# A change to a kernel

A Trainium2 kernel in Tile. Each change is traced through the code before it is run; then its result is given, and at the end why.

## The inputs

From the reference program:

~~~python
D_MODEL = 1024
BATCH = 1
SEQ = 512
DEPTH = 1
PLE_DIM = 256
MIX_WIDTH = D_MODEL
ATTN_WIDTH = MIX_WIDTH // 2
SGU_WIDTH = MIX_WIDTH - ATTN_WIDTH
HEAD_DIM = 64
N_ATTN_HEADS = ATTN_WIDTH // HEAD_DIM
N_SGU_GROUPS = 4
SGU_GROUP_DIM = SGU_WIDTH // N_SGU_GROUPS
SGU_CHUNK = 128
DILATION_PAIRS = ((128, 1), (512, 4), (2048, 16))
QBLK = 128
D_FF = ((8 * D_MODEL + 3 * 256 - 1) // (3 * 256)) * 256
PROJ_COLS = 3 * ATTN_WIDTH + 2 * SGU_WIDTH
EPS = 1e-6
NEG = -1e30
DEPTH_2 = 2
N_MIXERS = 2
N_A_LAYERS = (DEPTH_2 + 1) // 2
N_B_LAYERS = DEPTH_2 // 2
Q_BLOCK = 128
SB_HEADS = 16
SB_HEAD_DIM = D_MODEL // SB_HEADS
DSA_HEADS = 16
DSA_LATENT = 128
DSA_V_DIM = D_MODEL // DSA_HEADS
IDX_HEADS = 8
IDX_DIM = 64
TOPK_MAX = 256
DSA_IN = DSA_HEADS * DSA_LATENT + DSA_LATENT + IDX_HEADS * IDX_DIM + IDX_DIM + IDX_HEADS
NUM_BUCKETS = 32
MAX_DISTANCE = 128
FFN_DIM = 2816
CONV_W = 3
RMS_EPS = 1e-6
NEG_2 = -1e30
_drawn_inputs = setup_inputs
def setup_inputs(seed=0):
    out = dict(first_inputs(seed))
    for name, value in second_inputs(seed + 1).items():
        if name != "x":
            out[name + "_2"] = value
    return out
def setup_inputs(seed=0):
    import zlib
    import numpy as np
    out = dict(_drawn_inputs(seed))
    spreads = {}
    factors = {'sgu_ln_g': 3.478,
     'sgu_ln_b': 6.822,
     'b_pe_gate': 8.0,
     'ada_b_2': 6.372,
     'norm_mix_2': 6.356,
     'norm_ffn_2': 4.896,
     'dsa_q_norm_2': 8.0,
     'dsa_k_norm_2': 8.0,
     'rel_bias_2': 5.067,
     'ffn_conv_b_2': 8.0}
    for name, (base, spread) in spreads.items():
        noise = np.random.default_rng([zlib.crc32(name.encode()), seed]).standard_normal(out[name].shape)
        drawn = base * np.exp(spread * noise) if base else spread * noise
        out[name] = __import__('jax').numpy.asarray(drawn.astype(out[name].dtype))
    for name, factor in factors.items():
        out[name] = (out[name] * factor).astype(out[name].dtype)
    return out
~~~

## The kernel

This version passes the check below. Parts that the changes do not touch are left out, as marked.

~~~python
import math
from contextlib import ExitStack
import concourse.bass as bass
import concourse.tile as tile
from concourse import mybir
F32 = mybir.dt.float32
F32R = mybir.dt.float32r
BF16 = mybir.dt.bfloat16
AF = mybir.ActivationFunctionType
ALU = mybir.AluOpType
PSUM = bass.MemoryType.PSUM
P = 128
S = 512
NB = S // P
D = 1024
KD = D // P
DFF = 2816
KF = DFF // P
EPS = 1e-6
NEG = -1e30
SENT = -3.0e38
TOPK = 128
AH, SBH, DH, IH = 8, 16, 16, 8
UNIT = 1024
BANKS = {"mm": 3, "sc": 2, "po": 1}
COLS = {}
# ... lines 27 to 36 left out
NCOLS = _n
def t5_buckets():
    out = []
    for n in range(S):
        if n < 16:
            out.append(n)
        else:
            v = 16 + int(math.log(n / 16) / math.log(128 / 16) * 16)
            out.append(min(v, 31))
    return out
class K:
    def __init__(self, tc, a, stop=99):
        self.tc, self.nc, self.a, self.stop = tc, tc.nc, a, stop
        self.n = 0
        self.turn = 0
        self.last = None
    def t(self, pool, shape, dt=F32, tag="t", bufs=None):
        self.n += 1
        return pool.tile(list(shape), dt, name=f"{tag}_{self.n}", tag=tag, bufs=bufs)
    def order(self, on):
        self.last = [] if on else None
    def queue(self, ins):
        if self.last is not None:
            for before in self.last:
                self.tc.add_manual_dep(ins.ins, before.ins.name,
                                       mybir.DependencyInfo(mybir.DependencyClass.NoSync, mybir.DependencyReason.DATA),
                                       reason="issue order")
            self.last = [ins]
    def matmul(self, *args, **kw):
        self.queue(self.nc.tensor.matmul(*args, **kw))
    def transpose(self, *args):
        self.queue(self.nc.tensor.transpose(*args))
    def unit(self, src, widths=(512, 512), eng=None):
        nc = self.nc
        n = sum(widths)
        raw = self.t(self.wp, [P, UNIT], F32, "raw", bufs=4)
        nc.sync.dma_start(raw[:, :n], src[:, :n])
        out, c = [], 0
        for w in widths:
            hi = self.t(self.wp, [P, 512], F32R, "whi", bufs=7)
            lo = self.t(self.wp, [P, 512], F32R, "wlo", bufs=7)
            nc.scalar.copy(hi[:, :w], raw[:, c:c + w])
            (eng or nc.vector).tensor_sub(lo[:, :w], raw[:, c:c + w], hi[:, :w].bitcast(F32))
            out.append((hi, lo))
            c += w
        return out
    def mm3(self, out, wh, wl, xh, xl, start, stop):
        mm = self.matmul
        mm(out, wl, xh, start=start, stop=False)
        mm(out, wh, xh, start=False, stop=False)
        mm(out, wh, xl, start=False, stop=stop)
# ... lines 88 to 102 left out
    def slabs(self, pss, parts, xs, m=P, per=4, ks=None, n=None):
        for _ in self.slab_steps(pss, parts, xs, m, per, ks, n):
            pass
    def slab_steps(self, pss, parts, xs, m=P, per=4, ks=None, n=None):
        n = n or len(xs)
        pause = False
        for k in range(n) if ks is None else ks:
            xh, xl = xs[k]
            s = slice(k % per * m, k % per * m + m)
            for ps, w in zip(pss, parts):
                if pause:
                    yield
                pause = True
                hi, lo = w[k // per]
                self.mm3(ps, hi[:, s], lo[:, s], xh, xl, k == 0, k == n - 1)
    def tokmajor(self, pss, srcs, xs):
        for _ in self.tok_steps(pss, srcs, xs):
            pass
    def tok_steps(self, pss, srcs, xs):
        w = []
        for k in range(KD):
            xh, xl = xs(k) if callable(xs) else xs[k]
            if k % 2 == 0:
                w = self.unit(srcs[k // 2])
            hi, lo = w[k % 2]
            for tb in range(NB):
                ts = slice(tb * P, (tb + 1) * P)
                self.mm3(pss[tb], xh[:, ts], xl[:, ts], hi, lo, k == 0, k == KD - 1)
                if (k, tb) != (KD - 1, NB - 1):
                    yield
    def bank(self, tag):
        return self.t(self.pp, [P, S], F32, tag, bufs=BANKS[tag])
    def any_ps(self):
        self.turn = (self.turn + 1) % 5
        return self.bank("sc" if self.turn > 2 else "mm")
    def mm_ps(self):
        return self.bank("mm")
    def sc_ps(self):
        return self.bank("sc")
    def tr_ps(self):
        return self.t(self.pp, [P, 2, S], F32, "tt", bufs=1)[:, 0, :]
    def four(self):
        return [self.bank("mm"), self.bank("mm"), self.bank("mm"), self.bank("po")]
    def add_square(self, acc, src, pool=None, tag="acc", eng=None):
        if acc is None:
            return self.square(src, self.t(pool or self.sp, [P, S], F32, tag, bufs=1))
        (eng or self.nc.gpsimd).tensor_add(acc, acc, self.square(src))
        return acc
    def square(self, src, out=None):
        sq = self.t(self.sp, [P, S], F32, "sq", bufs=2) if out is None else out
        self.nc.scalar.activation(sq, src, AF.Square)
        return sq
# ... lines 155 to 170 left out
    def stats(self, src, ones, out=None):
        rc = self.norm_cols(src, ones)
        return rc, self.norm_rows(rc, out)
    def norm_cols(self, src, ones):
        nc = self.nc
        pc = self.tr_ps()
        for tb in range(NB):
            self.matmul(pc[:, tb:tb + 1], src[:, tb * P:(tb + 1) * P], ones[:, 0:1], start=True, stop=True)
        ms = self.t(self.sp, [P, NB], F32, "ms", bufs=2)
        nc.vector.tensor_scalar(ms, pc[:, :NB], EPS, None, op0=ALU.add)
        rc = self.t(self.sp, [P, NB], F32, "rc", bufs=3)
        nc.gpsimd.tensor_tensor(rc, ms, self.mhalf[:, :NB], op=ALU.pow)
        return rc
    def norm_rows(self, rc, out=None):
# ... lines 185 to 191 left out
        if out == "bc":
            R = self.t(self.cp, [P, D], F32, "bc", bufs=1)[:, :S]
        else:
            R = self.t(self.sp, [P, S], F32, "R", bufs=1) if out is None else out
        nc.vector.tensor_copy(R, pb)
        return R
    def split(self, src, i, kind="h", pool=None):
        pool = pool or self.xp
        hi = self.t(pool, [P, S], F32R, f"{kind}h{i}", bufs=1)
        lo = self.t(pool, [P, S], F32R, f"{kind}l{i}", bufs=1)
        self.nc.scalar.copy(hi, src)
        self.nc.vector.tensor_sub(lo, src, hi.bitcast(F32))
        return hi, lo
    def split_scaled(self, src, col, i, kind="h", pool=None):
        pool = pool or self.xp
        tags = (f"hl{2 * i}", f"hl{2 * i + 1}") if kind == "hl" else (f"{kind}h{i}", f"{kind}l{i}")
        hi, lo = (self.t(pool, [P, S], F32R, tag, bufs=1) for tag in tags)
        self.nc.scalar.activation(hi, src, AF.Copy, scale=col)
        self.nc.vector.scalar_tensor_tensor(lo, src, col, hi.bitcast(F32), op0=ALU.mult, op1=ALU.subtract)
        return hi, lo
    def col(self, name, i=0):
        c = COLS[name] + i
        return self.consts[:, c:c + 1]
    def build(self):
        tc, nc, a = self.tc, self.nc, self.a
        with ExitStack() as ctx:
            cp = ctx.enter_context(tc.tile_pool(name="const", bufs=1))
            self.wp = ctx.enter_context(tc.tile_pool(name="w", bufs=1))
            self.xp = ctx.enter_context(tc.tile_pool(name="x", bufs=1))
            self.sp = ctx.enter_context(tc.tile_pool(name="small", bufs=1))
            self.dp = ctx.enter_context(tc.tile_pool(name="dram", bufs=1, space=bass.MemoryType.DRAM))
            self.pp = ctx.enter_context(tc.tile_pool(name="banks", bufs=1, space=PSUM))
            self.cp = cp
            X = [self.t(self.xp, [P, S], F32, f"X{k}") for k in range(KD)]
# ... lines 226 to 245 left out
            self.c_row = self.dp.tile([1, D], F32, name="c_row", tag="c_row")
# ... lines 247 to 251 left out
            X, M, R = self.mixer_a(X)
# ... lines 253 to 270 left out
    def dump(self, X):
        for k in range(KD):
            self.nc.sync.dma_start(self.a["out"][:, k], X[k])
    def mixer_a(self, X):
        tc, nc, a = self.tc, self.nc, self.a
        xs = []
        def take(k):
            if k:
                nc.sync.dma_start(X[k], a["x"][:, k])
            xs.append(self.split_scaled(X[k], self.col("ln_pre_mix", k), k))
            return xs[k]
        with ExitStack() as ctx:
            mp = ctx.enter_context(tc.tile_pool(name="mixa", bufs=1))
            gctx = ctx.enter_context(ExitStack())
            pm2 = gctx.enter_context(tc.tile_pool(name="gate", bufs=1))
# ... lines 286 to 294 left out
            V = []
# ... lines 296 to 326 left out
            RB = self.t(pm2, [P, 4, P], F32, "RB")
# ... lines 328 to 353 left out
            at = ctx.enter_context(tc.tile_pool(name="atta", bufs=1))
# ... lines 355 to 357 left out
            def project(i, j):
                ps = self.mm_ps()
                yield from self.slab_steps([ps], [self.unit(w0[12 + 2 * i + j])], xs)
                if j == 0:
                    self.stack_q(qs[i % 2], ps, -0.125, R0)
                else:
                    ks[i] = self.stack_k(at, ps, R0)
            bias = {}
            def block(h, qb):
                if qb == 0:
                    bias[h] = self.t(at, [P, S], F32, "Bt", bufs=1)
                    nc.vector.scalar_tensor_tensor(bias[h], dist, 2.0 ** (-8.0 * (h + 1.0) / AH), base, op0=ALU.mult, op1=ALU.add)
                L = (qb + 1) * P
                ps = self.sc_ps()
                self.stacked(ps, qs[h // 2 % 2], ks[h // 2], h % 2, qb)
                sb = self.t(at, [P, S], F32, "sb", bufs=2)
                nm = self.t(at, [P, 1], F32, "nm", bufs=3)
                nc.vector.tensor_tensor_reduce(sb[:, :L], ps[:, :L], bias[h][:, S - L:], scale=1.0,
                                               scalar=3.0e38, op0=ALU.add, op1=ALU.min, accum_out=nm)
                return self.softmax(at, sb, nm, L, -1.0)
            def av(i, A):
                o, tr, mul = self.av(at, A, lambda kb, h: V[kb][:, (2 * i + h) * 64:(2 * i + h + 1) * 64], nc.scalar.copy)
                def end():
                    if i < 2:
                        ms[i] = self.split_scaled(o, self.col("attn_out_norm", i), i, "m", mp)
                    else:
                        ms[i] = self.split_scaled(o, self.col("attn_out_norm", i), i, "hl")
                    aacc[0] = self.add_square(aacc[0], o)
                return tr, mul, end
            M, macc = [], None
            def filler():
                for j in (1, 0):
                    yield from project(1, j)
                    yield
                rc = self.norm_cols(sacc, self.ones512)
                for i in (2, 3):
                    for j in (1, 0):
                        yield from project(i, j)
                        if i == 2 and j == 1:
                            Rs = self.norm_rows(rc, self.t(mp, [P, S], F32, "sacc", bufs=1))
                        yield
                for n in range(8):
                    ps = self.mm_ps()
                    yield from self.slab_steps([ps], [self.unit(a["w_out"][n][:, 512:], (512,))], ms[4:])
                    m = self.t(self.xp, [P, S], F32, f"hh{n}", bufs=1)
                    nc.vector.tensor_mul(m, ps, Rs)
                    M.append(m)
                    yield
            for j in (1, 0):
                for _ in project(0, j):
                    pass
            self.attend(AH // 2, block, av, filler(), (18, 16, 14, 12, 12), 8)
            aacc = aacc[0]
            pss = []
# ... lines 412 to 431 left out
        _, R = self.stats(macc, self.ones1k, out="bc")
        return X, M, R
    def attend(self, pairs, block, av, filler, budget, ahead=0):
        A = None
        self.order(True)
        for _ in range(ahead):
            next(filler, None)
        for i in range(-1, pairs):
            nxt, n = [[], []], budget[i + 1]
            if i >= 0:
                tr, mul, end = av(i, A)
            for s in range(8):
                if i + 1 < pairs:
                    nxt[s // NB].append(block(2 * i + 2 + s // NB, s % NB))
                if i >= 0 and s % 2:
                    tr(s // 2)
                    if s > 1:
                        mul(s // 2 - 1)
                for _ in range((s + 1) * n // 8 - s * n // 8):
                    next(filler, None)
            if i >= 0:
                mul(NB - 1)
                end()
            A = nxt
        for _ in filler:
            pass
        self.order(False)
    def stack_q(self, out, src, scale, R=None):
        nc = self.nc
        if R is not None:
            f = self.t(self.sp, [P, S], F32, "sq", bufs=2)
            nc.vector.scalar_tensor_tensor(f, src, scale, R, op0=ALU.mult, op1=ALU.mult)
            src, scale = f, 1.0
        for h in range(2):
            hs, other = slice(h * 64, h * 64 + 64), slice(64 - h * 64, 128 - h * 64)
            nc.scalar.activation(out[hs, h, :], src[hs], AF.Copy, scale=scale)
            nc.vector.scalar_tensor_tensor(out[other, h, :], src[hs], scale, out[hs, h, :].bitcast(F32),
                                           op0=ALU.mult, op1=ALU.subtract)
# ... lines 470 to 482 left out
    def stacked(self, ps, q, k, h, qb, stop=True):
        n = max((qb + 1) * P, 256)
        for j in (1, 0):
            self.matmul(ps[:, :n], q[:, h, qb * P:(qb + 1) * P], k[:, h % k.shape[1], j, :n], start=j == 1, stop=stop and j == 0)
    def post(self, X, M, R, k):
        self.nc.vector.tensor_mul(M[k], M[k], R)
        self.nc.vector.tensor_add(X[k], X[k], M[k])
# ... lines 490 to 513 left out
    def softmax(self, pool, sb, nm, L, sign):
        nc = self.nc
        e = self.t(pool, [P, L], F32, f"A{L}", bufs=4)
        den = self.t(pool, [P, 1], F32, "den", bufs=3)
        nc.scalar.activation(e, sb[:, :L], AF.Exp, bias=nm, scale=sign, accum_out=den)
        rd = self.t(pool, [P, 1], F32, "rd", bufs=2)
        nc.vector.reciprocal(rd, den)
        nc.vector.tensor_scalar(e, e, rd, None, op0=ALU.mult)
        return e
    def av(self, pool, A, V, copy):
        nc = self.nc
        out, at = self.bank("po"), {}
        def tr(kb):
            n = S - kb * P
            pt = self.t(self.pp, [P, 2, S], F32, "tt", bufs=1)
            for h in range(2):
                for qb in range(kb, NB):
                    self.transpose(pt[:, h, (qb - kb) * P:(qb - kb + 1) * P], A[h][qb][:, kb * P:(kb + 1) * P], self.ident)
            at[kb] = self.t(pool, [P, 2, S], F32, "AT", bufs=2)
            if copy is None:
                nc.vector.tensor_copy(at[kb][:, 0, :n], pt[:, 0, :n])
                nc.scalar.copy(at[kb][:, 1, :n], pt[:, 1, :n])
            else:
                copy(at[kb][:, :, :n], pt[:, :, :n])
        def mul(kb):
            for h in range(2):
                self.matmul(out[h * 64:h * 64 + 64, kb * P:], V(kb, h), at[kb][:, h, :S - kb * P], start=kb == 0, stop=kb == NB - 1)
        return out, tr, mul
    def ffn_a(self, X, M, R):
        tc, nc, a = self.tc, self.nc, self.a
        acc, xs = None, []
        with tc.tile_pool(name="ffn", bufs=1) as fp:
# ... lines 546 to 553 left out
            _, R = self.stats(acc, self.ones1k)
            self.ada = self.ada_steps(0)
            hs = []
            for n in range(KF):
                if n > 1:
                    for j in range(2):
                        ps.append(self.any_ps())
                        self.slabs(ps[-1:], [self.unit(a["w_gate_up"][2 * n + j])], xs)
                        self.step()
                pg, pu = ps[:2]
                ps = ps[2:]
# ... lines 565 to 581 left out
            for n in range(8):
# ... lines 583 to 585 left out
                nc.scalar.mul(M[n], ps, self.col("ln_post_ffn", n))
                self.step(2)
            _, R = self.stats(macc, self.ones1k, out="psum")
            E = []
# ... lines 590 to 608 left out
            for n in range(8):
# ... lines 610 to 618 left out
                self.finish(X, n, 0)
                self.step()
    def down(self, src, hs):
        ps = self.any_ps()
        w = self.unit(src[:, :1024]) + self.unit(src[:, 1024:2048]) + self.unit(src[:, 2048:], (512, 256))
        self.slabs([ps], [w], hs)
        return ps
    def broadcast_row(self, src):
        cb = self.t(self.cp, [P, D], F32, "bc", bufs=1)
        self.nc.sync.dma_start(cb, src)
        return cb
    def step(self, n=1):
        for _ in range(n):
            next(self.ada, None)
    def dots(self, jobs):
        nc, raw = self.nc, None
        for i, (src, row, out) in enumerate(jobs):
            raw = self.t(self.wp, [P, D], F32, "ada", bufs=1)
            nc.sync.dma_start(raw, src)
            yield
            self.tc.keep_in_program_order(
                nc.vector.tensor_tensor_reduce(raw, raw, row, scale=1.0, scalar=0.0, op0=ALU.mult, op1=ALU.add, accum_out=out))
    def ada_steps(self, l):
        nc, a = self.nc, self.a
        cb = self.broadcast_row(bass.AP(tensor=self.c_row.tensor, offset=self.c_row.offset, ap=[[0, P], [1, D]]))
        mod = self.mod[l]
        yield from self.dots([(a["ada_w"][l, f], cb, mod[:, f:f + 1]) for f in range(48)])
        c = COLS[f"ada_b{l}"]
        nc.vector.tensor_add(mod, mod, self.consts[:, c:c + 48])
        for j, norm in enumerate(("norm_mix", "norm_ffn")):
            c = COLS[f"{norm}{l}"]
            nc.vector.scalar_tensor_tensor(self.A[2 * l + j], mod[:, 24 * j + 8:24 * j + 16], 1.0, self.consts[:, c:c + KD],
                                           op0=ALU.add, op1=ALU.mult)
        for _ in range(3):
            yield
        pt = self.tr_ps()
        self.transpose(pt[:48, :P], mod, self.ident)
        rows = self.t(self.sp, [P, S], F32, "sq", bufs=2)[:48, :P]
        nc.scalar.copy(rows, pt[:48, :P])
        flat = self.dp.tile([48, P], F32, name=f"mods{l}", tag=f"mods{l}")
        nc.sync.dma_start(flat, rows)
        for j in range(2):
            b = 2 * l + j
            sh = self.broadcast_row(bass.AP(tensor=flat.tensor, offset=flat.offset + 24 * j * P, ap=[[0, P], [1, D]]))
            yield from self.dots([(a["w_first"][b, i], sh, self.bsh[b][:, i:i + 1]) for i in range(4)])
    def begin(self):
        self.acc, self.xd = None, []
    def finish(self, X, n, b):
        self.xd.append(self.split_scaled(X[n], self.A[b][:, n:n + 1], n))
        self.acc = self.add_square(self.acc, X[n])
    def residual(self, X, n, ps, l, gate, b):
        self.nc.vector.scalar_tensor_tensor(X[n], ps, self.mod[l][:, gate * 8 + n:gate * 8 + n + 1], X[n],
                                            op0=ALU.mult, op1=ALU.add)
        if b < 4:
            self.finish(X, n, b)
        else:
            self.nc.sync.dma_start(self.a["out"][:, n], X[n])
    def enter(self, X, b, ws):
        nc = self.nc
        pss = [self.bank("mm"), self.bank("mm"), self.bank("sc"), self.bank("po")]
        w = self.units(ws)
        self.slabs(pss, w, self.xd, ks=range(0, 2))
        rc = self.norm_cols(self.acc, self.ones1k)
        self.slabs(pss, w, self.xd, ks=range(2, 4))
        R = self.norm_rows(rc)
        self.slabs(pss, w, self.xd, ks=range(4, KD))
        def slab(i, out=None, raw=False):
            u = self.t(self.sp, [P, S], F32, "sq", bufs=2) if out is None else out
            nc.vector.tensor_mul(u, pss[i], R)
            if raw:
                return u, self.bsh[b][:, i:i + 1]
            nc.scalar.activation(u, u, AF.Identity, bias=self.bsh[b][:, i:i + 1])
            return u
        mod, sh = self.mod[b // 2], 24 * (b % 2)
        def operand(pool, tag):
            xs = []
            for k in range(KD):
                hi = self.t(self.xp, [P, S], F32R, f"hh{k}", bufs=1)
                lo = self.t(self.xp, [P, S], F32R, f"hl{k}", bufs=1)
                f = self.t(pool, [P, S], F32, tag(k), bufs=1)
                (nc.gpsimd if k % 4 else nc.vector).tensor_mul(f, X[k], R)
                nc.vector.tensor_scalar(f, f, self.A[b][:, k:k + 1], mod[:, sh + k:sh + k + 1], op0=ALU.mult, op1=ALU.add)
                nc.scalar.copy(hi, f)
                nc.vector.tensor_sub(lo, f, hi.bitcast(F32))
                xs.append((hi, lo))
            return xs
        return slab, operand
    def project(self, X, src, ms, l, gate, b):
        state = {}
        def start(k):
            if not state:
                state.update(ps=[self.mm_ps() for _ in range(3)], w=self.units([src[i] for i in range(3)]), k=0)
            for j in range(state["k"], k):
                yield from self.slab_steps(state["ps"], state["w"], ms, ks=[j], n=KD)
                yield
            state["k"] = k
        def fourth(k):
            state["ps"].append(self.sc_ps())
            state["w"].append(self.unit(src[3]))
            yield from self.slab_steps(state["ps"][3:], state["w"][3:], ms, ks=range(k), n=KD)
            yield
        def rest():
            self.begin()
            ps, w = state["ps"], state["w"]
            self.slabs(ps, w, ms, ks=range(state["k"], KD))
            for n in range(KD):
                if not ps:
                    ps = [self.mm_ps()]
                    self.slabs(ps, [self.unit(src[n])], ms)
                self.residual(X, n, ps.pop(0), l, gate, b)
        return start, fourth, rest
    def mixer_sb(self, X):
        tc, nc, a = self.tc, self.nc, self.a
        with tc.tile_pool(name="sb", bufs=1) as mp:
            w = a["sb_w_in"]
            slab, operand = self.enter(X, 0, [w[8 + i] for i in range(4)])
            identb = self.t(mp, [P, P], BF16, "identb")
            nc.vector.tensor_copy(identb, self.ident)
            dmask = self.t(mp, [P, S], F32, "keep", bufs=2)[:, :P]
            nc.vector.memset(dmask, 0.0)
            nc.gpsimd.affine_select(dmask, dmask, pattern=[[-1, P]], compare_op=ALU.is_gt, fill=NEG, base=0, channel_multiplier=1)
            dmaskb = self.t(mp, [P, P], BF16, "dmaskb")
            nc.vector.tensor_copy(dmaskb, dmask)
            zero = self.t(mp, [P, 1], F32, "zero")
            nc.vector.memset(zero, 0.0)
            V = [self.t(mp, [P, 1024], F32, f"v{tb}") for tb in range(NB)]
            qs, ks = [self.t(mp, [P, 2, S], F32R, f"qs{b}") for b in range(2)], {}
            def take(i, j, src):
                if j == 0:
                    self.stack_q(qs[i % 2], src, 0.125)
                else:
                    ks[i] = self.stack_k(mp, src)
            xs = operand(mp, lambda k: f"mh{k}" if k < 6 else f"ml{k - 6}")
            for i in range(2):
                for j in range(2):
                    take(i, j, slab(2 * i + j))
            def values(half, pv):
                yield from self.tok_steps(pv, [w[4 * half + i] for i in range(4)], xs)
                for tb in range(NB):
                    nc.scalar.copy(V[tb][:, half * 512:(half + 1) * 512], pv[tb])
            ms = []
            def block(h, qb):
                L = (qb + 1) * P
                ps = self.sc_ps()
                self.stacked(ps, qs[h // 2 % 2], ks[h // 2], h % 2, qb, False)
                self.matmul(ps[:, L - P:L], identb, dmaskb, start=False, stop=True)
                keep = self.t(mp, [P, S], F32, "keep", bufs=2)
                nc.scalar.activation(keep[:, :L], ps[:, :L], AF.Sigmoid, scale=-1.0)
                beta = self.t(mp, [P, L], F32, f"A{L}", bufs=4)
                nc.scalar.activation(beta, ps[:, :L], AF.Sigmoid)
                nc.vector.tensor_tensor_scan(keep[:, :L][:, ::-1], keep[:, :L][:, ::-1], zero.to_broadcast([P, L]), 1.0,
                                             op0=ALU.mult, op1=ALU.add)
                nc.gpsimd.tensor_mul(beta[:, :L - 1], beta[:, :L - 1], keep[:, 1:L])
                return beta
            def av(i, A):
                o, tr, mul = self.av(mp, A, lambda kb, h: V[kb][:, (2 * i + h) * 64:(2 * i + h + 1) * 64], None if i == 7 else nc.vector.tensor_copy)
                def end():
                    if i < 6:
                        ms.append(self.split(o, i, "m", mp))
                        return
                    m = self.t(mp, [P, 2, 2, S], F32R, "k", bufs=2)
                    nc.scalar.copy(m[:, 0, 0, :], o)
                    nc.vector.tensor_sub(m[:, 0, 1, :], o, m[:, 0, 0, :].bitcast(F32))
                    ms.append((m[:, 0, 0, :], m[:, 0, 1, :]))
                return tr, mul, end
            def filler():
                tt = self.t(self.pp, [P, 2, S], F32, "tt", bufs=1)
                yield from values(1, [tt[:, 0, :], tt[:, 1, :], self.bank("po"), self.mm_ps()])
                yield
                for i in range(2, 8):
                    for j in (1, 0):
                        pq = self.mm_ps()
                        yield from self.slab_steps([pq], [self.unit(w[8 + 2 * i + j])], xs)
                        take(i, j, pq)
                        yield
                yield from start(KD - 1)
                yield from fourth(KD - 1)
            for _ in values(0, [self.mm_ps(), self.mm_ps(), self.mm_ps(), self.sc_ps()]):
                pass
            start, fourth, rest = self.project(X, a["sb_w_out"], ms, 0, 2, 1)
            self.attend(SBH // 2, block, av, filler(), (38, 16, 16, 16, 16, 16, 10, 12, 16))
            rest()
    def ffn_conv(self, X, l):
        tc, nc, a = self.tc, self.nc, self.a
        with tc.tile_pool(name="ffn", bufs=1) as fp:
            w = a["ffn_w_up"][l]
            cc = self.t(fp, [P, 4, 44], F32, "conv")
            nc.sync.dma_start(cc, a["conv"][l])
            slab, operand = self.enter(X, 2 * l + 1, [w[i] for i in range(4)])
            xs = operand(fp, lambda k: f"Hh{14 + k}")
            if l == 0:
                self.ada = self.ada_steps(1)
            hs = []
            for n in range(KF):
                ys = []
                for j in range(2):
                    if n < 2:
                        ps = slab(2 * n + j)
                    else:
                        ps = self.any_ps()
                        self.slabs([ps], [self.unit(w[2 * n + j])], xs)
                        self.step(0 if n < 5 else 1 + j)
                    f = j * KF + n
                    y = self.t(fp, [P, S], F32, "gu"[j], bufs=2)
                    tap = [cc[:, t, f:f + 1] for t in range(3)]
                    nc.scalar.activation(y, ps, AF.Identity, bias=cc[:, 3, f:f + 1], scale=tap[2])
                    for d in (1, 2):
                        nc.vector.scalar_tensor_tensor(y[:, d:], ps[:, :S - d], tap[2 - d], y[:, d:], op0=ALU.mult, op1=ALU.add)
                    ys.append(y)
                g, u = ys
                nc.scalar.activation(g, g, AF.Silu)
                nc.gpsimd.tensor_mul(g, g, u)
                hs.append(self.split(g, n, "H", fp))
            self.begin()
            for n in range(8):
                ps = self.down(a["ffn_w_down"][l, n], hs)
                self.step(2)
                self.residual(X, n, ps, l, 5, 2 * l + 2)
    def mixer_dsa(self, X):
        tc, nc, a = self.tc, self.nc, self.a
        with ExitStack() as ctx:
            Tw = self.Tw
            mp = ctx.enter_context(tc.tile_pool(name="dsa", bufs=1))
            w = a["dsa_w_in"]
            slab, operand = self.enter(X, 2, [w[i] for i in range(4)])
            xs = operand(mp, lambda k: f"q{8 + k}")
            lat = slab(0, self.t(mp, [P, S], F32, "q13"))
            def index_query(i, u, bias):
                q = self.t(mp, [P, 2, S], F32R, f"v{i}")
                for h in range(2):
                    hs, other = slice(h * 64, h * 64 + 64), slice(64 - h * 64, 128 - h * 64)
                    nc.scalar.activation(q[hs, h, :], u[hs], AF.Identity, bias=bias[hs])
                    nc.vector.scalar_tensor_tensor(q[other, h, :], u[hs], bias[hs], q[hs, h, :].bitcast(F32),
                                                   op0=ALU.add, op1=ALU.subtract)
                return q
            qi = [index_query(i, *slab(1 + i, raw=True)) for i in range(3)]
            pq = self.mm_ps()
            self.slabs([pq], [self.unit(w[4])], xs)
            q = self.t(mp, [P, 2, S], F32R, "v3")
            self.stack_q(q, pq, 1.0)
            qi.append(q)
            pk = self.mm_ps()
            self.slabs([pk[:72]], [self.unit(w[5], (288, 288))], xs, m=72)
            ki = self.t(mp, [P, 1, 2, S], F32R, "AT", bufs=2)
            for h in range(2):
                hs = slice(h * 64, h * 64 + 64)
                nc.scalar.copy(ki[hs, 0, 0, :], pk[0:64])
                if h == 0:
                    nc.vector.tensor_sub(ki[hs, 0, 1, :], pk[0:64], ki[hs, 0, 0, :].bitcast(F32))
                else:
                    nc.scalar.copy(ki[hs, 0, 1, :], ki[0:64, 0, 1, :].bitcast(F32))
            wiT = self.t(mp, [P, S], F32, "Th", bufs=2)[:IH]
            nc.scalar.mul(wiT, pk[64:72], IH ** -0.5)
            pw = self.tr_ps()
            for qb in range(NB):
                self.transpose(pw[:, qb * IH:(qb + 1) * IH], wiT[:, qb * P:(qb + 1) * P], self.ident[:IH, :IH])
            wi = self.t(mp, [P, NB, IH], F32, "wi")
            nc.vector.tensor_copy(wi, pw[:, :NB * IH].rearrange("p (b h) -> p b h", b=NB))
            work = [None] * NB
            for qb in range(1, NB):
                L = (qb + 1) * P
                isc = self.t(mp, [P, L], F32, f"isc{qb}")
                for h in range(IH):
                    ps = self.sc_ps()
                    self.stacked(ps, qi[h // 2], ki, h % 2, qb)
                    r = self.t(mp, [P, S], F32, "sb", bufs=2)
                    nc.scalar.activation(r[:, :L], ps[:, :L], AF.Relu)
                    if h == 0:
                        nc.vector.tensor_scalar(isc[:, :L], r[:, :L], wi[:, qb, 0:1], None, op0=ALU.mult)
                    else:
                        nc.vector.scalar_tensor_tensor(isc[:, :L], r[:, :L], wi[:, qb, h:h + 1], isc[:, :L],
                                                       op0=ALU.mult, op1=ALU.add)
                nc.gpsimd.affine_select(isc[:, L - P:L], isc[:, L - P:L], pattern=[[-1, P]], compare_op=ALU.is_ge,
                                        fill=NEG, base=0, channel_multiplier=1)
                work[qb] = isc
            def rounds(n):
                for _ in range(n):
                    for qb in range(1, NB):
                        L = (qb + 1) * P
                        m8 = self.t(mp, [P, 8], F32, "m8", bufs=8)
                        nc.vector.max(m8, work[qb][:, :L])
                        nc.vector.match_replace(work[qb][:, :L], m8, work[qb][:, :L], SENT)
            ones32 = self.t(mp, [P, 32], F32, "ones32")
            nc.vector.memset(ones32, 1.0 / DH / 8)
            Q, rq = [], []
            def query(h, n):
                pq = self.mm_ps()
                yield from self.slab_steps([pq], [self.unit(w[6 + h], eng=nc.gpsimd)], xs)
                q = self.t(mp, [P, S], F32, f"q{h}")
                nc.scalar.copy(q, pq)
                Q.append(q)
                rounds(n)
            def norms(h):
                rows = self.t(self.sp, [P, S], F32, "R", bufs=1)
                for j in range(4):
                    sq = self.square(Q[h - 3 + j])
                    yield
                    pn, js = self.sc_ps(), slice(j * 32, (j + 1) * 32)
                    self.matmul(pn[js], ones32, sq, start=True, stop=True)
                    nc.scalar.copy(rows[js], pn[js])
                yield
                yield
                pt = self.sc_ps()
                for qb in range(NB):
                    self.transpose(pt[:, qb * P:(qb + 1) * P], rows[:, qb * P:(qb + 1) * P], self.ident)
                ms_ = self.t(mp, [P, NB, 4], F32, "qms", bufs=2)
                nc.vector.tensor_scalar(ms_, pt.rearrange("p (b j r) -> p b j r", b=NB, j=4)[:, :, :, 0], EPS, None, op0=ALU.add)
                r_ = self.rsqrt(ms_.rearrange("p b j -> p (b j)"), f"rq{h // 4}", 1, 128.0 ** -0.5, mp)
                rq.append(r_.rearrange("p (b j) -> p b j", b=NB))
            for h in range(4):
                for _ in query(h, 2):
                    pass
            for _ in norms(3):
                pass
            Rk = self.t(mp, [P, S], F32, "bm", bufs=2)
            self.stats(self.square(lat), self.ones128, out=Rk)
            gg = self.t(mp, [P, 1], F32, "gg")
            nc.vector.tensor_mul(gg, self.col("dsa_q_norm"), self.col("dsa_k_norm"))
            kn = self.t(mp, [P, S], F32, "kn")
            nc.vector.scalar_tensor_tensor(kn, lat, gg, Rk, op0=ALU.mult, op1=ALU.mult)
            lh = self.t(mp, [P, S], F32R, "q14")
            ll = self.t(mp, [P, S], F32R, "q15")
            nc.scalar.copy(lh, lat)
            nc.vector.tensor_sub(ll, lat, lh.bitcast(F32))
            wu = self.unit(a["dsa_w_uv"])
            V = [self.t(mp, [P, 1024], F32, f"v{tb}") for tb in range(NB)]
            for half in range(2):
                for tb in range(NB):
                    ts = slice(tb * P, (tb + 1) * P)
                    ps = self.mm_ps()
                    self.mm3(ps, lh[:, ts], ll[:, ts], wu[half][0], wu[half][1], True, True)
                    nc.scalar.copy(V[tb][:, half * 512:(half + 1) * 512], ps)
            for h in range(4, 8):
                for _ in query(h, 2):
                    pass
            for _ in norms(7):
                pass
            pick = [None] * NB
            for qb in range(NB):
                L = (qb + 1) * P
                if qb == 0:
                    pk_ = self.t(mp, [P, L], F32, "pick0")
                    nc.vector.memset(pk_, 0.0)
                else:
                    pk_ = work[qb]
                    nc.vector.tensor_scalar(pk_[:, :L], work[qb][:, :L], SENT, NEG, op0=ALU.not_equal, op1=ALU.mult)
                nc.gpsimd.affine_select(pk_[:, L - P:L], pk_[:, L - P:L], pattern=[[-1, P]], compare_op=ALU.is_ge,
                                        fill=NEG, base=0, channel_multiplier=1)
                pick[qb] = pk_
            ms = []
            Ts = {}
            def block(h, qb):
                if qb == 0:
                    Ts[h] = self.t(mp, [P, S], F32, "Th", bufs=2)
                    nc.sync.dma_start(Ts[h], bass.AP(tensor=Tw.tensor, offset=Tw.offset + h * 1024, ap=[[1, P], [1, S]]))
                L = (qb + 1) * P
                ps = self.sc_ps()
                self.matmul(ps[:, :L], Q[h][:, qb * P:(qb + 1) * P], kn[:, :L], start=True, stop=True)
                bm = self.t(mp, [P, S], F32, "bm", bufs=2)
                nc.gpsimd.tensor_add(bm[:, :L], Ts[h][:, :L][:, ::-1], pick[qb][:, :L])
                sb = self.t(mp, [P, S], F32, "sb", bufs=2)
                nc.vector.scalar_tensor_tensor(sb[:, :L], ps[:, :L], rq[h // 4][:, qb, h % 4:h % 4 + 1], bm[:, :L],
                                               op0=ALU.mult, op1=ALU.add)
                nm = self.t(mp, [P, 1], F32, "nm", bufs=4)
                nc.vector.tensor_reduce(nm, sb[:, :L], axis=mybir.AxisListType.X, op=ALU.max, negate=True)
                return self.softmax(mp, sb, nm, L, 1.0)
            def av(i, A):
                o, tr, mul = self.av(mp, A, lambda kb, h: V[kb][:, (2 * i + h) * 64:(2 * i + h + 1) * 64], nc.scalar.copy)
                def end():
                    hi = self.t(mp, [P, S], F32R, f"q{2 * i}")
                    lo = self.t(mp, [P, S], F32R, f"q{2 * i + 1}")
                    nc.scalar.copy(hi, o)
                    nc.vector.tensor_sub(lo, o, hi.bitcast(F32))
                    ms.append((hi, lo))
                return tr, mul, end
            def filler():
                norm = iter(())
                for h in range(8, 16):
                    for _ in query(h, 0):
                        yield
                        next(norm, None)
                    yield
                    if h in (11, 15):
                        norm = norms(h)
                for _ in start(KD - 1):
                    yield
                    next(norm, None)
                yield from fourth(KD - 1)
            start, fourth, rest = self.project(X, a["dsa_w_out"], ms, 1, 2, 3)
            self.attend(DH // 2, block, av, filler(), (14, 12, 12, 10, 12, 12, 5, 5, 12))
            rest()
    def rel_bias(self, pool):
        nc, a = self.nc, self.a
        rb = self.t(self.cp, [DH, 32], F32, "rb")
        nc.gpsimd.dma_start(rb, a["rel_bias"])
        row = self.t(pool, [P, 2, S], F32, "AT", bufs=2).rearrange("p a b -> p (a b)")[:DH]
        b = t5_buckets()
        runs = []
        for x in range(1024):
            v = b[min(max(x - P + 1, 0), S - 1)]
            if runs and runs[-1][0] == v:
                runs[-1][2] = x + 1
            else:
                runs.append([v, x, x + 1])
        for v, x0, x1 in runs:
            nc.gpsimd.tensor_copy(row[:, x0:x1], rb[:, v:v + 1].to_broadcast([DH, x1 - x0]))
        self.Tw = self.dp.tile([DH, 1024], F32, name="Tw", tag="Tw")
        nc.gpsimd.dma_start(self.Tw, row)
def lay_out(i):
    import numpy as np
    def c(x):
        return np.ascontiguousarray(x)
    def fm(w):
        k, n = w.shape
        return c(w.reshape(k // P, P, n // P, P).transpose(2, 1, 0, 3).reshape(n // P, P, k))
    def tm(w):
        m = w.shape[1] // 512
        return c(w.reshape(4, 2, P, m, 512).transpose(3, 0, 2, 1, 4).reshape(4 * m, P, 1024))
    def pairs(a, b):
        return c(np.stack([fm(a), fm(b)], 1).reshape(-1, P, a.shape[0]))
    def cols(v):
        return v.reshape(-1, P).T
    i = {k: np.asarray(v) for k, v in i.items()}
    o = {}
    o["x"] = c(i["x"][0].T.reshape(KD, P, S).transpose(1, 0, 2))
    o["p"] = c(i["p"][0, 0].T.reshape(2, P, S).transpose(1, 0, 2))
    w = i["w_in"][0]
    o["w_in"] = c(np.concatenate([tm(w[:, 2048:]), fm(w[:, 1536:2048]), tm(w[:, 1024:1536]), pairs(w[:, :512], w[:, 512:1024])]))
    o["w_out"] = fm(i["w_out"][0])
    w = i["w_gate_up"][0]
    o["w_gate_up"] = pairs(w[:, :DFF], w[:, DFF:])
    o["w_down"] = fm(i["w_down"][0])
    o["w_pe_gate"] = fm(i["w_pe_gate"][0])
    o["w_pe_proj"] = c(fm(i["w_pe_proj"][0]).reshape(2, 4, P, 256).transpose(0, 2, 1, 3).reshape(2, P, UNIT))
    o["wsT"] = c(i["w_spatial"][0].transpose(2, 0, 1))
    o["b_spatial"] = c(i["b_spatial"][0].reshape(1, 512))
    o["sgu_ln_b"] = c(i["sgu_ln_b"][0].reshape(1, P))
    w = i["sb_w_in_2"][0]
    o["sb_w_in"] = c(np.concatenate([tm(w[:, 2048:]), pairs(w[:, :1024], w[:, 1024:2048])]))
    o["sb_w_out"] = fm(i["sb_w_out_2"][0])
    w = i["dsa_w_in_2"][0]
    last = w[:, 2688:2760].reshape(KD, P, 72).transpose(1, 0, 2).reshape(1, P, 576)
    last = np.concatenate([last, np.zeros((1, P, 448), np.float32)], 2)
    o["dsa_w_in"] = c(np.concatenate([fm(w[:, 2048:2176]), fm(w[:, 2176:2688]), last, fm(w[:, :2048])]))
    o["dsa_w_uv"] = c(i["dsa_w_uv_2"][0].transpose(1, 0, 2).reshape(P, 1024))
    o["dsa_w_out"] = fm(i["dsa_w_out_2"][0])
    o["rel_bias"] = c(i["rel_bias_2"].T)
    o["ffn_w_up"] = c(np.stack([pairs(w[:, :DFF], w[:, DFF:]) for w in i["ffn_w_up_2"]]))
    o["ffn_w_down"] = c(np.stack([fm(w) for w in i["ffn_w_down_2"]]))
    o["ada_w"] = c(i["ada_w_2"].transpose(0, 2, 1).reshape(2, 48, P, D))
    o["c"] = c(i["c_2"].reshape(1, D))
    sb, ds, up = i["sb_w_in_2"][0], i["dsa_w_in_2"][0], i["ffn_w_up_2"]
    first = []
    for l in range(2):
        if l == 0:
            first += [sb[:, x:x + P] for x in (0, 1024, P, 1024 + P)]
        else:
            first += [ds[:, 2048 + x:2048 + x + P] for x in (0, P, 2 * P, 3 * P)]
        first += [up[l][:, x:x + P] for x in (0, DFF, P, DFF + P)]
    o["w_first"] = c(np.stack([f.T for f in first]).reshape(4, 4, P, D))
    parts = {
        "norm_mix0": i["norm_mix_2"][0], "norm_mix1": i["norm_mix_2"][1],
        "norm_ffn0": i["norm_ffn_2"][0], "norm_ffn1": i["norm_ffn_2"][1],
        "dsa_q_norm": i["dsa_q_norm_2"], "dsa_k_norm": i["dsa_k_norm_2"],
        "ada_b0": i["ada_b_2"][0], "ada_b1": i["ada_b_2"][1],
    }
    o["conv"] = c(np.concatenate([i["ffn_conv_w_2"], i["ffn_conv_b_2"][:, None]], 1).reshape(2, 4, 44, P).transpose(0, 3, 1, 2))
    o["consts"] = c(np.concatenate([cols(parts[n] if n in parts else i[n]) for n in COLS], 1))
    return o
def kernel(_stop=99, **inputs):
    import numpy as np
    import concourse.bacc as bacc
    from concourse.bass_utils import run_bass_kernel_spmd
    nc = bacc.Bacc("TRN2", target_bir_lowering=False, num_devices=1)
    arrays, args = {}, {}
    for name, v in lay_out(inputs).items():
        arrays[f"in_{name}"] = v
        args[name] = nc.dram_tensor(f"in_{name}", v.shape, mybir.dt.from_np(v.dtype), kind="ExternalInput").ap()
    args["out"] = nc.dram_tensor("out_x", (P, KD, S), F32, kind="ExternalOutput").ap()
    with tile.TileContext(nc) as tc:
        K(tc, args, _stop).build()
    r = run_bass_kernel_spmd(nc, [arrays], core_ids=[0])
    got = r.results[0]["out_x"]
    return np.ascontiguousarray(got.transpose(1, 0, 2).reshape(1, D, S).transpose(0, 2, 1))
~~~

## The check

Each version is built for the chip and then run in the instruction-level simulator with its race detector on. The run must end, and the outputs must be finite and agree with the reference within bounds. A version can fail by a data race, a semaphore race, a deadlock, NaN or inf, wrong values, a read of memory that it has not written, or a refusal by the build. The simulator fills memory that was never written with NaN and refuses most reads of bytes that still belong to an earlier tile. Tile gives a tile its slot at its first write; tiles of one tag take their slots in the order in which the code first writes them, while other ready work may be reordered; a deadlock over slots is found when the kernel is built.

## Change 1, to the kernel above

~~~diff
--- before.py
+++ after.py
@@ -817,7 +817,7 @@
                     else:
                         ps = self.any_ps()
                         self.slabs([ps], [self.unit(w[2 * n + j])], xs)
-                        self.step(0 if n < 5 else 1 + j)
+                        self.step()
                     f = j * KF + n
                     y = self.t(fp, [P, S], F32, "gu"[j], bufs=2)
                     tap = [cc[:, t, f:f + 1] for t in range(3)]
@@ -832,7 +832,7 @@
             self.begin()
             for n in range(8):
                 ps = self.down(a["ffn_w_down"][l, n], hs)
-                self.step(2)
+                self.step(3)
                 self.residual(X, n, ps, l, 5, 2 * l + 2)
     def mixer_dsa(self, X):
         tc, nc, a = self.tc, self.nc, self.a
~~~

### Trace

1. Hunks.
- Hunk 1, `ffn_conv` up loop: `self.step(0 if n < 5 else 1 + j)` becomes `self.step()`. It moves the pace of `self.ada` and so touches tags "ada" (bufs=1), "bc" (bufs=1), "tt", "sq", and `mod`, `A`, `bsh`.
- Hunk 2, down loop: `self.step(2)` becomes `self.step(3)`, placed before `residual`, which calls `finish`.

2. Yields in `ada_steps(1)`. `dots` yields once per job, after the DMA and before the reduce.
- Steps 1 to 48 issue the 48 `ada_w` loads; step s also emits reduce s-1.
- Step 49 emits reduce 48, `tensor_add(mod, ...)`, the writes of `A[2]` and `A[3]`, then the first bare yield. Steps 50 and 51 are bare yields.
- Step 52 emits the transpose, `rows`, `flat`, the `sh` broadcast for b=2, and the first `w_first` load.
- Steps 53 to 55: loads 2 to 4. Step 56: the last reduce of `bsh[2]`, the broadcast for b=3, its first load. Steps 57 to 59: loads. Step 60: the last reduce into `bsh[3][:, 3:4]`.
All work needs 60 steps.

3. Old count, l=0: n=5..21 gives 17 trips × (1+2) = 51 in the up loop, so `A[2]` is written at step 49, before the down loop. The down loop adds 16, total 67.

4. New count, l=0. The step sits in the `else` branch, so only n=2..21 count: 20 × 2 = 40. Down loop running totals, taken before each `residual`: n=0: 43, n=1: 46, n=2: 49, n=3: 52, n=4: 55, n=5: 58, n=6: 61, n=7: 64. The total 64 passes 60, so `bsh[2]` is complete before `enter(X, 2, ...)` in `mixer_dsa` reads it. That part closes.

5. Does the down loop read anything the generator makes? `self.residual(X, n, ps, l, 5, 2 * l + 2)` with l=0 reads `self.mod[0]`, which `ada_steps(0)` writes, and `ada_steps(1)` leaves alone. Then `if b < 4: self.finish(X, n, b)` with b=2, and `finish` runs `self.split_scaled(X[n], self.A[b][:, n:n + 1], n)`. So `A[2]` is read on every trip of the down loop.

6. Who writes `A[2]`? The printed writer is `scalar_tensor_tensor(self.A[2 * l + j], ...)` in `ada_steps(1)`, with l=1, j=0, at step 49.
- n=0: the count is 43. `activation(hi, src, AF.Copy, scale=col)` reads `A[2][:, 0:1]` six steps before the write is traced.
- n=1: the count is 46; `A[2][:, 1:2]` is read before the write as well.
- n=2: the count is 49; the write is emitted inside `self.step(3)`, ahead of `residual`. From here through n=7 the read follows the write.
Dependencies follow trace order, so for n=0 and n=1 the later write is ordered behind the reads, never ahead of them. The first access to `A[2]` in the program is a read.

7. The allocation of `self.A` lies in the left-out lines of `build`; the printed lines show no other write to `A[2]`. On those lines the tile has had no first write, and so no slot of written data, when ScalarE reads it as `scale` and VectorE reads it as the pointer scalar in `scalar_tensor_tensor(lo, src, col, ...)`. This is a read of memory never written. Were the read let through, NaN would enter `xd[0]` and `xd[1]`, then the four `pss` banks of `enter`, the latent and the index queries.

8. Earlier start of the generator, n=2 instead of n=5. The first step runs `broadcast_row` into "bc". The prior "bc" tile is `sh` of `ada_steps(0)` for b=1; its readers write `bsh[1]`, which `slab` consumes at n=0 and n=1, all traced earlier. The slot frees without needing later work. "ada" alternates load and reduce on one slot, each reduce traced before the next load. No cycle forms here.

9. Step 52 now falls at down trip n=3. "tt" is free there, since `norm_cols` and `norm_rows` of `enter` are long finished. `rows` takes one of two "sq" slots, shared with `square` in `add_square`; its only reader is `nc.sync.dma_start(flat, rows)`, traced straight after. The old code reached step 52 in the down loop too, at n=0, and the release does not depend on the trip. The `sh` broadcast waits for `cb`, whose last reader was reduce 48.

10. l=1: `self.ada` is exhausted, `next(self.ada, None)` does nothing, and b=4 skips `finish`. No tiles, shapes or operands are new, so space is unchanged.

11. Weighing. The totals suffice for `bsh`, and no slot cycle appears. The fault certain on every schedule is the read of `A[2][:, 0:1]` at down trip n=0 of `ffn_conv(X, 0)`, at step 43 against a write at step 49, repeated at n=1. NaN downstream would come only after it. The version is expected to fail on a read of memory never written.

Verdict before the run: it reads memory that it has not written, or goes out of bounds (chance of passing: 4 in 100).

### Result

The version read memory that it had not written, or went out of bounds.

~~~text
RuntimeError: Attempt to read data for sbuf tensor A2_21_107 (id: 26) accessed memory that's uninitialized
~~~

## Trying a fix

Steps 4 to 7 of the trace found this. The uninitialized tensor `A2_21_107` is `self.A[2]`, first read by `finish` in down trip 0 of `ffn_conv(X, 0)` at count 43, while `ada_steps(1)` writes it at step 49. A repair has to supply the six missing steps before that read.

~~~diff
--- before.py
+++ after.py
@@ -831,4 +831,5 @@
                 hs.append(self.split(g, n, "H", fp))
             self.begin()
+            self.step(6)
             for n in range(8):
                 ps = self.down(a["ffn_w_down"][l, n], hs)
~~~

The up loop still takes 40 steps, `self.step(6)` brings 46, and `self.step(3)` in down trip 0 reaches 49 before `residual`, so `A[2]` is written before its first read. The total becomes 70, above the 60 needed for `bsh[3]`. Six loads now follow one another on the single "ada" slot, but each waits only for a reduce traced earlier. At l=1 the generator is exhausted. A second fault hidden by the first remains a small risk. Chance of passing: 93 in 100.

The patched version passed the check.

The pass confirms that the write of `A[2]` now comes before `finish` first reads it; the patched version was not run on a chip. This cures the fault by supplying the missing advances, with both changed lines kept. It gives up the even pace: six advances stand together between the loops. Extra advances inside the up loop would be another place for them. The totals of 49 and 70 recount correctly.

## Why change 1 failed

The rule comes from the code: a column of `self.A[2]` must be written before `finish` uses it as a scale, and the write is traced only on advance 49 of `ada_steps(1)`. The passing kernel was protected by `self.step(0 if n < 5 else 1 + j)`, whose 17 × 3 = 51 advances all came before the down loop.

A chip would be harmed too (not run): `xd[0]` and `xd[1]` would be scaled by stale SBUF bytes and feed `lat` and three index queries through `enter`.

The trace in hindsight. Step 6 decided it, and its counts of 43 and 46 against 49 hold, as do 51, 40, 60 and 64 elsewhere in the trace.

Step 7 rested on the left-out lines of `build` holding no other write to `A[2]`; the message confirms that the bytes read were uninitialized. Step 8 assumed which "bc" tile came last, and step 9 leaned on the left-out part of `norm_rows` and partly on what the old code did. The patched version built and ran to the end, so no slot deadlock appears in it, with step 52 at down trip n=1 instead of n=3. The error of the failing version likely comes from the simulator, after a successful build, which would settle the same for that version. The NaN path of step 7 was not run. The trace named no second fault, and the run of the patched version showed none.

To carry over. When a change alters how often an interleaved generator is advanced, number the advance at which each of its outputs is written and compare it with the running count at that output's first read. A sufficient final total does not show that an early reader is served.
